# A change to a kernel

A Trainium2 kernel in Tile. Each change is traced through the code before it is run; then its result is given, and at the end why.

## The inputs

From the reference program:

~~~python
D_MODEL = 1024
BATCH = 1
SEQ = 1024
DEPTH = 1
DEC_BATCH = 8
DEC_SEQ = 16
PAST_LEN = 512
CHUNK = 64
MIX_WIDTH = D_MODEL
DN_WIDTH = MIX_WIDTH // 2
DN_HEADS = 4
DN_HEAD_DIM = DN_WIDTH // DN_HEADS
CONV_WIDTH = 4
CONV_CH = 3 * DN_WIDTH
POOL_WIDTH = MIX_WIDTH - DN_WIDTH
POOL_WINDOWS = (2, 4, 8, 16)
POOL_GROUPS = len(POOL_WINDOWS)
POOL_GROUP_DIM = POOL_WIDTH // POOL_GROUPS
POOL_HIST = max(POOL_WINDOWS) - 1
D_FF = 2816
N_IN = 4 * DN_WIDTH + 2 * DN_HEADS + POOL_WIDTH
EPS = 1e-6
kernel_name = "hybrid_deltanet_pool_macaron_step"
_drawn_inputs = setup_inputs
def setup_inputs(seed: int = 0) -> dict:
    key = jax.random.key(seed)
    ks = jax.random.split(key, 24)
    f32 = jnp.float32
    nrm = lambda k, shape, s: jax.random.normal(k, shape, f32) * s
    dt = jnp.exp(jax.random.uniform(ks[10], (DEPTH, DN_HEADS), f32, np.log(1e-3), np.log(1e-1)))
    return {
        "x_prompt": nrm(ks[0], (BATCH, SEQ, D_MODEL), 1.0),
        "x_sample": nrm(ks[1], (DEC_BATCH, DEC_SEQ, D_MODEL), 1.0),
        "state_delta": nrm(ks[2], (DEPTH, DEC_BATCH, DN_HEADS, DN_HEAD_DIM, DN_HEAD_DIM), 0.05),
        "state_conv": nrm(ks[3], (DEPTH, DEC_BATCH, CONV_WIDTH - 1, CONV_CH), 1.0),
        "state_pool": nrm(ks[4], (DEPTH, DEC_BATCH, POOL_HIST, POOL_WIDTH), 1.0),
        "norm_ffn1": 1.0 + nrm(ks[5], (DEPTH, D_MODEL), 0.02),
        "w_ffn1_gate": nrm(ks[6], (DEPTH, D_MODEL, D_FF), D_MODEL ** -0.5),
        "w_ffn1_up": nrm(ks[7], (DEPTH, D_MODEL, D_FF), D_MODEL ** -0.5),
        "w_ffn1_down": nrm(ks[8], (DEPTH, D_FF, D_MODEL), D_FF ** -0.5),
        "norm_mix": 1.0 + nrm(ks[9], (DEPTH, D_MODEL), 0.02),
        "w_in": nrm(ks[11], (DEPTH, D_MODEL, N_IN), D_MODEL ** -0.5),
        "conv_w": nrm(ks[12], (DEPTH, CONV_WIDTH, CONV_CH), CONV_WIDTH ** -0.5),
        "a_log": jnp.log(jax.random.uniform(ks[13], (DEPTH, DN_HEADS), f32, 1.0, 16.0)),
        "dt_bias": dt + jnp.log(-jnp.expm1(-dt)),
        "o_norm": 1.0 + nrm(ks[14], (DEPTH, DN_HEAD_DIM), 0.02),
        "w_pool": nrm(ks[15], (DEPTH, POOL_GROUPS, POOL_GROUP_DIM, POOL_GROUP_DIM), POOL_GROUP_DIM ** -0.5),
        "pool_scale": 1.0 + nrm(ks[16], (DEPTH, POOL_WIDTH), 0.02),
        "w_out": nrm(ks[17], (DEPTH, MIX_WIDTH, D_MODEL), MIX_WIDTH ** -0.5),
        "norm_ffn2": 1.0 + nrm(ks[18], (DEPTH, D_MODEL), 0.02),
        "w_ffn2_gate": nrm(ks[19], (DEPTH, D_MODEL, D_FF), D_MODEL ** -0.5),
        "w_ffn2_up": nrm(ks[20], (DEPTH, D_MODEL, D_FF), D_MODEL ** -0.5),
        "w_ffn2_down": nrm(ks[21], (DEPTH, D_FF, D_MODEL), D_FF ** -0.5),
        "norm_final": 1.0 + nrm(ks[22], (D_MODEL,), 0.02),
    }
def setup_inputs(seed=0):
    import zlib
    import numpy as np
    out = dict(_drawn_inputs(seed))
    spreads = {}
    factors = {'norm_ffn1': 4.562,
     'o_norm': 8.0,
     'pool_scale': 5.667,
     'norm_ffn2': 8.0,
     'norm_final': 2.812}
    for name, (base, spread) in spreads.items():
        noise = np.random.default_rng([zlib.crc32(name.encode()), seed]).standard_normal(out[name].shape)
        drawn = base * np.exp(spread * noise) if base else spread * noise
        out[name] = __import__('jax').numpy.asarray(drawn.astype(out[name].dtype))
    for name, factor in factors.items():
        out[name] = (out[name] * factor).astype(out[name].dtype)
    return out
~~~

## The kernel

This version passes the check below. Parts that the changes do not touch are left out, as marked.

~~~python
from contextlib import ExitStack
import concourse.bass as bass
import concourse.tile as tile
from concourse import mybir
from concourse._compat import with_exitstack
F32 = mybir.dt.float32
F32R = mybir.dt.float32r
AF = mybir.ActivationFunctionType
ALU = mybir.AluOpType
AX = mybir.AxisListType
P = 128
PRIO = 0
D = 1024
KT = D // P
DFF = 2816
NF = DFF // P
SEQ = 1024
NB, NS = 8, 16
TOK = SEQ + NB * NS
# ... lines 20 to 25 stand in the diff
C_E16 = 12 * P
C_IND = C_E16 + 16
C_REC = C_IND + 8
C_END = C_REC + 64
@with_exitstack
def trunk(ctx: ExitStack, tc: tile.TileContext, xin, s0, convst, poolst, cm_in, vec_in, small_in,
          wg1, wu1, wd1, win, wab_in, wpool_in, wout, wg2, wu2, wd2,
          y_out, pdelta, pconv, ppool, sdelta, sconv, spool, x_keep, *g_keep):
    nc = tc.nc
    V, A, G, T, SY = nc.vector, nc.scalar, nc.gpsimd, nc.tensor, nc.sync
    class Products:
        t = 0.0
        def put(self, r, time):
            self.t += time
        def matmul(self, out, lhs, rhs, **k):
            n = 1
            for d in out.shape[1:]:
                n *= d
            self.put(nc.tensor.matmul(out, lhs, rhs, **k),
                     n / 2400 + .003 if lhs.dtype == F32R else max(n, lhs.shape[-1]) / 600)
        def transpose(self, out, lhs, rhs):
            self.put(nc.tensor.transpose(out, lhs, rhs), out.shape[-1] / 1200)
    T = Products()
# ... lines 49 to 55 left out
    def pt(tag, shape=None):
        t = psum.tile([P, 512], F32, tag=tag, name=nm("ps_" + tag))
        return t
# ... lines 59 to 70 left out
    def region(tag, dt=F32):
        return main.tile([P, SIZE[tag]], dt, tag=tag, name=nm(tag))
# ... lines 73 to 75 left out
    def x_new(c):
        X[c] = [region(f"x{c}{i}").rearrange("p (k n) -> p k n", k=KT // 2) for i in range(2)]
# ... lines 78 to 82 left out
    def xk(c, k):
        return X[c][k // 4][:, k % 4, :]
    class Slots:
        def __init__(self):
            self.mem, self.n = {}, {}
        def place(self, t, *items):
            o = 0
            for tag, cols, bufs in items:
                for _ in range(bufs):
                    self.mem.setdefault(tag, []).append(t[:, o:o + cols])
                    o += cols
            assert o <= t.shape[-1], (o, items)
        def get(self, tag, *dims, slot=None):
            ring = self.mem[tag]
            if slot is None:
                slot = self.n.get(tag, 0)
                self.n[tag] = slot + 1
            size = 1
            for d in dims:
                size *= d
            t = ring[slot % len(ring)][:, :size]
            if len(dims) == 2:
                t = t.rearrange("p (a b) -> p a b", a=dims[0])
            if len(dims) == 3:
                t = t.rearrange("p (a b c) -> p a b c", a=dims[0], b=dims[1])
            return t
    W = {}
    pending = []
    def pace(ins, most=1):
        with tc.issue_after(ins):
            for _ in range(min(most, len(pending))):
                pending.pop(0)()
    def weights(raws, splits):
        W.update(raws=raws, splits=splits, i=0)
    def load_unit(src, rows=None, e=None):
        return split_unit(fetch_unit(src, rows), e)
    def fetch_unit(src, rows=None, most=1):
        i = W["i"]
        W["i"] += 1
        m = len(rows) * P if rows else src.shape[-1]
        raw = region(W["raws"][i % len(W["raws"])])[:, :m]
        if rows:
            o = 0
            while o < len(rows):
                n = 1
                while o + n < len(rows) and rows[o + n] == rows[o] + n:
                    n += 1
                ins = SY.dma_start(raw[:, o * P:(o + n) * P], src[:, rows[o] * P:(rows[o] + n) * P]).ins
                o += n
        else:
            ins = SY.dma_start(raw, src).ins
        pace(ins, most)
        return i, raw
    def split_unit(unit, e=None):
        i, raw = unit
        m = raw.shape[-1]
        hi, lo = [region(t, F32R)[:, :m] for t in W["splits"][i % len(W["splits"])]]
        A.copy(hi, raw)
        (e or V).tensor_sub(lo, raw, hi.bitcast(F32))
        return [t.rearrange("p (k c) -> p k c", c=P) for t in (hi, lo)]
# ... lines 143 to 145 left out
    def mm3(out, whi, wlo, mhi, mlo, start, stop):
        T.matmul(out, whi, mhi, start=start, stop=False)
        T.matmul(out, whi, mlo, start=False, stop=False)
        T.matmul(out, wlo, mhi, start=False, stop=stop)
# ... lines 150 to 168 left out
    def rstd_rest(n, accs, r):
        if not isinstance(accs, list):
            accs = [accs]
        at = [min(i, n - P) for i in range(0, n, P)]
        ss = pt("d")[:, :len(at)]
        for i, a in enumerate(at):
            for j, acc in enumerate(accs):
                T.matmul(ss[:, i:i + 1], acc[:, a:a + P], ones[:, 0:1], start=j == 0, stop=j == len(accs) - 1)
        rt = const.tile([P, 4], F32, tag="rt", name=nm("rt"), bufs=3)[:, :len(at)]
        V.tensor_scalar(rt, ss, 1.0 / D, EPS, ALU.mult, ALU.add)
        G.tensor_tensor(rt, rt, mhalf[:, :len(at)], ALU.pow)
        yield
        pr = pt("d")[:, :n]
        for i, a in enumerate(at):
            T.matmul(pr[:, a:a + P], rt[:, i:i + 1].to_broadcast([P, P]), ident, start=True, stop=True)
        A.copy(r, pr)
        return pr
    def rstd_of(c, tmp, r, fast):
        for _ in rstd_parts(c, tmp, r, fast):
            pass
        return r
    def scale_split(c, wi, hi, lo, tiles=range(KT)):
        for k in tiles:
            w = vec[:, wi * 8 + k:wi * 8 + k + 1]
            A.mul(hi[k], xk(c, k), w)
            V.scalar_tensor_tensor(lo[k], xk(c, k), w, hi[k].bitcast(F32), ALU.mult, ALU.subtract)
    def h_tiles(c):
        n = CHUNKS[c][1]
# ... lines 197 to 204 stand in the diff
        def split(name, src):
            t = region(f"B{STEPS.index(name)}", F32R)[:, :8 * N].rearrange("p (s k n) -> p s k n", s=2, k=4)
            A.copy(t[:, 0], src)
            V.tensor_sub(t[:, 1], src, t[:, 0].bitcast(F32))
            op[name] = [[t[:, s, k, :] for k in range(4)] for s in range(2)]
        (l1, l2), (r1, r2) = X[1], X[2]
        for c in (1, 2):
            r = ns.get("r", N)
            for _ in rstd_parts(c, lambda tag: ns.get(tag, 512), r):
                yield
            for k in range(KT):
# ... lines 216 to 270 stand in the diff
            V.tensor_mul(sg, pg, RB)
            A.activation(sg, sg, AF.Silu)
# ... lines 273 to 285 stand in the diff
            A.mul(c3, be, -1.0)
            return c3, sm
        def left_gate(al, g1, g2):
            p1, ga = gs.get("p1", N), pt("b")[:, :N]
            w1 = piece(g1)
            product(al, w1, op["B11"])
            A.copy(p1, al)
            w2 = piece(g2)
            product(ga, w2, op["B21"])
            V.tensor_add(p1, p1, ga)
            A.activation(p1, p1, AF.Silu)
            return p1, w1, w2
        def right_gate(al, sm, g2, c3):
            c2, de = gs.get("c2", N), pt("d")[:, :N]
            product(al, piece(sm), op["T2"], False)
            V.tensor_sub(c2, al, c3)
            product(de, piece(sm, g2), op["B22"])
            V.tensor_add(c2, c2, de)
            A.activation(c2, c2, AF.Silu)
            return c2
        def right_up(f, al, g1, u1, c2, c3):
# ... lines 307 to 317 stand in the diff
        op = {}
        build = operands(wi, op)
        def opening():
            raws = [gs.get("raw", 1024) for _ in range(4)]
            w = [[r[:, i * 512:(i + 1) * 512] for r in raws[2 * f:2 * f + 2] for i in range(2)] for f in range(2)]
            for i, (src, j) in enumerate(((wg, 0), (wu, 0), (wg, 1), (wu, 1))):
                x0[i]()
                SY.dma_start(w[0][j + 2 * (src is wu)], src[0][:, j * 512:(j + 1) * 512])
            SY.dma_start(ident, cm_in[:, :P])
            for src, raw in zip((wg, wu), raws[2:]):
                ins = SY.dma_start(raw, src[1]).ins
            pace(ins, len(pending))
            ps = [(pt("b")[:, :N0], pt("a")[:, :N0]) for _ in range(2)]
            g1, g2, u1, u2 = w[0]
            ws = []
            for i, src in enumerate((g1, u1, g2, u2)):
                scale_split(0, wi, *H, range(2 * i, 2 * i + 1))
                if i % 2 == 0:
                    ws.append(piece(src))
                scale_split(0, wi, *H, range(2 * i + 1, 2 * i + 2))
                if i % 2 == 1:
                    ws.append(piece(src))
                    product(ps[0][0], ws[i - 1], H0[i // 2], i == 1, i == 3)
                    product(ps[0][1], ws[i], H0[i // 2], i == 1, i == 3)
            done = [gated0(f, *ps[f]) for f in range(2)]
# ... lines 343 to 357 left out
        for _ in norm:
            pass
        for f in range(2 if x0 else 0, ahead):
            g1, g2, u1, u2 = load(f)
            pg, pu = pt("b")[:, :N0], pt("a")[:, :N0]
            done = gated0(f, pg, pu)
            product(pg, piece(g1), H0[0], True, False)
            product(pg, piece(g2), H0[1], False, True)
            next(done)
            product(pu, piece(u1), H0[0], True, False)
            next(build, None)
            product(pu, piece(u2), H0[1], False, True)
            next(done)
            next(build, None)
        for _ in build:
            pass
        temps()
        for f in range(ahead, NF):
            g1, g2, u1, u2 = w = load(f)
            c3, sm = fifth(w)
            al = pt("a")[:, :N]
            p1, w1, w2 = left_gate(al, g1, g2)
            pg, pu = pt("b")[:, :N0], pt("c")[:, :N0]
            done = gated0(f, pg, pu)
# ... lines 382 to 393 stand in the diff
        nxt = None
        for f in range(ahead):
            if not nxt:
                w = load(f, 2)
                nxt = w, fifth(w)
            (g1, g2, u1, u2), (c3, sm) = nxt
            al = pt("a")[:, :N]
# ... lines 401 to 445 stand in the diff
        x_new(0)
        x0 = []
        for i in range(2):
            for j in range(2):
                o = i * 4 * N0 + j * 2 * N0
                x0.append(lambda i=i, j=j, o=o: SY.dma_start(
                    X[0][i][:, 2 * j:2 * j + 2, :].rearrange("p k n -> p (k n)"), src[:, o:o + 2 * N0]))
        H = h_tiles(0)
        cs = Slots()
        cs.place(region("A4"), ("sg", N0, 2), ("su", N0, 1), ("rb", N0, 1))
        cs.place(region("A5", F32R), ("go", 2 * N0, 2))
        ns = Slots()
        ns.place(region("A6"), ("nacc", 512, 1), ("nsq", 512, 2))
        RB = cs.get("rb", N0)
        norm = rstd_parts(0, lambda tag: ns.get(tag, 512), RB, True, 4)
        if first:
            for c in (1, 2):
                x_new(c)
                pending.append(lambda c=c: x_dma(c, xin))
        else:
            for t in x0:
                t()
            for c in (1, 2):
                x_dma(c, x_keep, True)
            scale_split(0, wi, *H)
# ... lines 471 to 505 stand in the diff
        n = 2 * CHUNKS[c][1]
        left = list(rows)
        for tag in where:
            t = region(tag, F32R)
# ... lines 510 to 516 stand in the diff
        for i in range(2):
            pending.append(lambda i=i: SY.dma_start(X[c][i].rearrange("p k n -> p (k n)"), dram[:, o + i * n:o + (i + 1) * n]))
    def rest():
        while pending:
# ... lines 521 to 527 stand in the diff
    cm = region("Q")[:, :C_END]
    SY.dma_start(cm, cm_in)
    def cmat(c):
        return cm[:, c:c + P]
    ms.place(region("A4"), ("raw", WIDE, 2), ("ss", 32, 2), ("sss", 32, 2), ("ucar", 60, 1), ("cst", 288, 1))
    ms.place(region("A5"), ("Xs", 768, 1), ("DT", 512, 1), ("MV", 512, 1), ("DTs", P, 1), ("Vns", P, 1))
    ms.place(region("A6"), ("z", WIDE, 1), ("Vc", 64, 1), ("Uc", 64, 1), ("tu", 64, 1), ("wpl", P, 1), ("sso", 1, 8), ("tt", 1, 8),
             ("half", 8, 1), ("small", 8, 1), ("nega", NH, 1), ("cout", 36, 1), ("Xss", 192, 1), ("Vc", 64, 1), ("vn", P, 2),
             ("sc", 120, 2), ("av", 80, 1), ("gm", 32, 1))
    ms.place(region("R2"), ("eglS", 32, 1), ("scout", 288, 1), ("Vcs", 16, 2), ("Ucs", 16, 1), ("tus", 16, 1))
    ms.place(region("R3"), ("big", 1024, 1))
    ms.place(region("B0"), ("k", 640, 1), ("q", 640, 1), ("gate", 640, 2))
    ms.place(region("B6"), ("k", 640, 1), ("q", 640, 1), ("kd", 512, 2), ("r", P, 1), ("rs", P, 1))
    ms.place(region("B1"), ("Vn", 512, 2), ("Tt", 512, 1), ("merge", 512, 1), ("U", 512, 1))
    ms.place(region("B2"), ("U", 512, 1), ("v", 640, 1), ("rstd", 640, 1), ("S", P, 5), ("vns", P, 1))
    ms.place(region("B3", F32R), ("ozh", 640, 1), ("ozl", 640, 1), ("omh", 640, 1), ("oml", 640, 1))
    ms.place(region("B5"), ("vs", 512, 2), ("AT", 512, 2), ("osb", P, 4))
    rb = mt("rstd", 640)
    small = mt("small", 8)
    SY.dma_start(small, small_in)
# ... lines 548 to 569 left out
    R = [mt("big", 512), rb[:, :320], rb[:, 320:]]
    ROWS = ((0, 1, 2, 0), (1, 0, 2, 1))
    def mix_block(blk, hb, extra, zrow):
        chunks = [0] if blk == 0 else [1, 2]
        nu = 4 if blk == 0 else 5
        nt = nu * P
# ... lines 576 to 636 left out
        def project(w, evac):
            whi, wlo = w
            for i, ((o, n), (hi, lo)) in enumerate(zip(offs, H)):
                ps = pt("a")[:, :n]
# ... lines 641 to 654 left out
        def conv_proj(j, h):
            ti = j * 4 + h
            w = load_mix(win[ti], 'qkv'[j])
            raw = mt("raw", WIDE)
# ... lines 659 to 691 left out
        def oz_split(src, hi=None, lo=None, e=None):
            if hi is None:
                hi, lo = mt("ozh", 640), mt("ozl", 640)
# ... lines 695 to 699 left out
        def get(tag, n, *dims):
            return mt(tag, 4, *dims)[:, :n] if n > 1 else mt(tag + "s", 1, *dims)
# ... lines 702 to 765 left out
        def inverse(pw):
            n, Vn, Vc = pw["n"], pw["Vn"], pw["Vc"]
            Xs = get("Xs", n, 192)
# ... lines 769 to 860 left out
        def chain(h, pw, gate):
            n = pw["n"]
            done = []
# ... lines 864 to 902 left out
        def chain_sample(h, pw, gate):
# ... lines 904 to 936 left out
            for j in range(2):
                ps = pt("c")
# ... lines 939 to 956 left out
        def means(g):
            win_ = WINS[g]
            w = load_mix(win[16 + g], 'm')
            raw = mt("raw", WIDE)
# ... lines 961 to 973 left out
            parts = [(raw[:, 0:527].unsqueeze(1), 0, z[:, :512].unsqueeze(1), 512)]
            if blk == 1:
                parts.append((sv, 527, z[:, 512:640].rearrange("p (b t) -> p b t", b=NB), NS))
            for src, base, dst, L in parts:
# ... lines 978 to 984 left out
                sm = cur[:, :, have - L:have]
# ... lines 986 to 992 left out
        def mapped(g, z, wpl):
            for o, n in offs:
                ps = pt("d")[:, :n]
# ... lines 996 to 998 left out
        def part_of(w, h):
# ... lines 1000 to 1032 left out
            if w == "x":
                om[h] = oz_split(mz[h][0][:, :nt], mt("omh", 640), mt("oml", 640), G)
                yield 1.5
            if w == "o":
                oz = oz_split(gt[h][:, :nt])
                yield 1.5
                yield from out_part(h, oz, om[h])
                return 0.5
            if w == "r":
                sq = mt("z", 640)
                for c in (1, 2):
                    rstd_of(c, pair(z2, sq[:, :320], sq[:, 320:]), R[c], True)
                yield 1
        return part_of
    def pair(acc, *sq):
        turn = [0]
        def get(tag):
            if tag == "nacc":
                return acc
            turn[0] += 1
            return sq[turn[0] % 2]
# ... lines 1054 to 1060 stand in the diff
    blocks = {"A": mix_block(0, hb, ahead, lambda g: z2 if g % 2 == 0 else mt("z", WIDE))}
    def second():
        rows = []
        for tag in ("A0", "A1", "A2", "A3", "B4"):
            t = region(tag, F32R)
            rows += [t[:, i * 320:(i + 1) * 320] for i in range(SIZE[tag] // 320)]
        hb = {c: [rows[16 * (c - 1) + 8 * s:16 * (c - 1) + 8 * s + 8] for s in range(2)] for c in (1, 2)}
        for c in (1, 2):
            scale_split(c, 1, *hb[c])
        blocks["B"] = mix_block(1, hb, kept, lambda g: mt("z", WIDE))
        yield 1.5
    kept = {}
    def spill():
        x_dma(0, x_keep, True)
        kept.update(ms_extra(region("x00"), 640))
        xs = region("x01")
        ms.place(xs, ("S8", 1024, 1), ("kds", P, 2), ("vss", P, 2), ("ATs", P, 2), ("Us", P, 2))
# ... lines 1078 to 1087 left out
    after = {n: set() for n in names}
# ... lines 1089 to 1131 left out
    T.t = 0.0
    done, live = {}, {}
    cur = None
    left = list(urgent)
    while left or fill or live or cur:
# ... lines 1137 to 1139 left out
        if cur is None and fill and all(i in done for i in after[fill[0]]):
# ... lines 1141 to 1148 left out
        else:
            raise AssertionError((left[:9], fill[:3]))
        T.t = max(T.t, e[0])
        if e[1] is None:
            e[1] = task(n)
        try:
            lat = next(e[1])
        except StopIteration as stop:
            lat = None
            done[n] = e[0] if stop.value is None else T.t + stop.value * 1.35
        if lat is None:
            if cur and cur[0] == n:
                cur = None
            else:
                del live[n]
        else:
            e[0] = T.t + lat * 1.35
            if cur and cur[0] == n:
                cur[1:] = e
    SY.dma_start(pconv, cout.rearrange("p t j -> p (t j)"))
# ... lines 1169 to 1194 stand in the diff
            x, w = xk(c, k), vec[:, 24 + k:25 + k]
            if k in pool:
                A.mul(x, x, w)
                G.tensor_tensor(x, x, r, ALU.mult)
# ... lines 1199 to 1207 stand in the diff
    r, c = i[:, None], i[None, :]
    same = r // 16 == c // 16
    mats = [r == c, r <= c, r > c, (r <= c) & same, (r > c) & same, same]
    for s in (16, 32, 64):
        mats.append((r // (2 * s) == c // (2 * s)) & (r // s % 2 == 0) & (c // s % 2 == 1))
    out = [m.astype(np.float32) * np.ones((P, P), np.float32) for m in mats]
    out += [-out[5], np.where(out[1] > 0, 0, -1e30).astype(np.float32), np.where(out[3] > 0, 0, -1e30).astype(np.float32)]
    out.append((r % 16 == np.arange(16)[None]).astype(np.float32))
    out.append((r // 16 == np.arange(8)[None]).astype(np.float32))
    rec = np.ones((P, 4, 16), np.float32)
    for g, w in enumerate(WINS):
        for t in range(w):
            rec[:, g, t] = w / min(w, t + 1)
    out.append(rec.reshape(P, 64))
    return np.ascontiguousarray(np.concatenate(out, axis=1))
_OUTS = [("y", (P, KT * TOK)), ("pdelta", (NH, P, P)), ("pconv", (P, 36)), ("ppool", (P, 60)),
         ("sdelta", (NH, P, NB * P)), ("sconv", (P, 12 * NB * 3)), ("spool", (4, P, NB * HIST))]
def kernel(**inputs):
    import numpy as np
    import concourse.bacc as bacc
    from concourse.bass_utils import run_bass_kernel_spmd
    i = {k: np.asarray(v) for k, v in inputs.items()}
    x = np.concatenate([i["x_prompt"].reshape(SEQ, D), i["x_sample"].reshape(NB * NS, D)], axis=0)
# ... lines 1231 to 1237 stand in the diff
    win = cols(np.concatenate([w_in[:, :2048], w_in[:, 2056:]], axis=1))
    wab = w_in[:, 2048:2056].reshape(KT, P, 8).transpose(1, 0, 2).reshape(P, 64)
    vec = np.concatenate(
        [i[n].reshape(KT, P).T for n in ("norm_ffn1", "norm_mix", "norm_ffn2", "norm_final")]
        + [i["conv_w"][0].reshape(4, 12, P).transpose(2, 1, 0).reshape(P, 48)]
        + [i["pool_scale"].reshape(4, P).T, np.full((P, 4), -0.5, np.float32), i["o_norm"].reshape(P, 1)], axis=1)
    small = np.broadcast_to(np.concatenate([i["dt_bias"][0], i["a_log"][0]]), (P, 8))
    wo = i["w_out"][0].reshape(KT, P, D)
    arrays = {
        "xin": xin,
        "s0": i["state_delta"][0].transpose(1, 2, 0, 3).reshape(NH, P, NB * P),
        "convst": i["state_conv"][0].reshape(NB, 3, 12, P).transpose(3, 2, 0, 1).reshape(P, -1),
        "poolst": i["state_pool"][0].reshape(NB, HIST, 4, P).transpose(2, 3, 0, 1).reshape(4, P, -1),
# ... lines 1251 to 1253 left out
        "wg1": cols(i["w_ffn1_gate"][0]), "wu1": cols(i["w_ffn1_up"][0]), "wd1": downs(i["w_ffn1_down"][0]),
        "win": win, "wab": wab,
        "wpool": i["w_pool"][0],
        "wout": np.stack([wo[:NH], wo[:NH - 1:-1]], axis=2).reshape(NH, P, 2, 2, 512).transpose(0, 3, 1, 2, 4).reshape(KT, P, D),
        "wg2": cols(i["w_ffn2_gate"][0]), "wu2": cols(i["w_ffn2_up"][0]), "wd2": downs(i["w_ffn2_down"][0]),
    }
    arrays = {"in_" + k: np.ascontiguousarray(v) for k, v in arrays.items()}
    nc = bacc.Bacc("TRN2", target_bir_lowering=False, num_devices=1, dynamic_dma_scratch_size=4096)
# ... lines 1262 to 1268 stand in the diff
    r = {k: np.asarray(r["out_" + k]) for k, _ in _OUTS}
    y = np.empty((TOK, D), np.float32)
    for o, n in CHUNKS:
        y[o:o + n] = r["y"][:, o * KT:(o + n) * KT].reshape(P, KT, n).transpose(2, 1, 0).reshape(n, D)
    return (
        y[:SEQ].reshape(1, SEQ, D),
        np.ascontiguousarray(y[SEQ:]).reshape(NB, NS, D),
        r["pdelta"].reshape(1, 1, NH, P, P),
        np.ascontiguousarray(r["pconv"].reshape(P, 12, 3).transpose(2, 1, 0)).reshape(1, 1, 3, 1536),
        np.ascontiguousarray(r["ppool"].reshape(P, 4, HIST).transpose(2, 1, 0)).reshape(1, 1, HIST, 512),
        np.ascontiguousarray(r["sdelta"].reshape(NH, P, NB, P).transpose(2, 0, 1, 3)).reshape(1, NB, NH, P, P),
        np.ascontiguousarray(r["sconv"].reshape(P, 12, NB, 3).transpose(2, 3, 1, 0)).reshape(1, NB, 3, 1536),
        np.ascontiguousarray(r["spool"].reshape(4, P, NB, HIST).transpose(2, 3, 0, 1)).reshape(1, NB, HIST, 512),
    )
~~~

## The check

Each version is built for the chip and then run in the instruction-level simulator with its race detector on. The run must end, and the outputs must be finite and agree with the reference within bounds. A version can fail by a data race, a semaphore race, a deadlock, NaN or inf, wrong values, a read of memory that it has not written, or a refusal by the build. The simulator fills memory that was never written with NaN and refuses most reads of bytes that still belong to an earlier tile. Tile gives a tile its slot at its first write; tiles of one tag take their slots in the order in which the code first writes them, while other ready work may be reordered; a deadlock over slots is found when the kernel is built. The race detector takes semaphore waits and drains, with what follows from them, as order. Queue order serves between TensorE's matmuls and transposes, except in the row-tile case below; on another engine it does not order a compute instruction's write after an earlier compute instruction's read, whatever the distance. It also counts as data races, when nothing orders them, two engines on one PSUM bank and 32-partition quadrant, reads included; two matmuls from different row tiles of one tiling mode into one bank and quadrant; and two Pool instructions in which different Q7 cores both read or both write the same 16 partitions, the cores being counted from each operand's start partition. A wait on an engine's compute instruction covers its earlier compute instructions. Most reads of SBUF or PSUM bytes last written under another tensor's name are refused, padding included.

## Change 1, to the kernel above

~~~diff
--- before.py
+++ after.py
@@ -20,6 +20,8 @@
 NH = 4
 EPS = 1e-6
 CHUNKS = [(0, 512), (512, 320), (832, 320)]
+GROUPS = [(0, 4), (4, 3), (7, 4)]
+ORDER = [2 * i + j for p, n in GROUPS for j in range(2) for i in range(p, p + n)]
 HIST = 15
 WINS = (2, 4, 8, 16)
 C_ID, C_TRI, C_STRIL, C_TRIS, C_STRILS, C_BLK, C_M16, C_M32, C_M64, C_NBLK, C_LOW, C_LOWS = [i * P for i in range(12)]
@@ -197,8 +199,52 @@
         t = [region(f"A{i}", F32R).rearrange("p (k n) -> p k n", n=n) for i in range(4)]
         return [[t[2 * j + k // 4][:, k % 4, :] for k in range(KT)] for j in range(2)]
     STEPS = "B11 B21 T2 T1 T3 T4 B22".split()
+    DOWN = "T1 B11 B21 T2 B22 T3 T4".split()
     N = CHUNKS[1][1]
     N0 = CHUNKS[0][1]
+    class Blocks:
+        def __init__(self, ring):
+            self.gs, self.ring, self.n = Slots(), ring, 0
+        def piece(self, *src, more=None):
+            m = src[0].shape[-1]
+            t = region(self.ring[self.n % len(self.ring)], F32R)
+            self.n += 1
+            hi, lo = t[:, :m], t[:, 512:512 + m]
+            if len(src) == 2:
+                t = self.gs.get("s", m)
+                G.tensor_add(t, *src)
+                src = [t]
+            src = src[0]
+            if more:
+                G.tensor_add(more[0], src, more[1])
+            A.copy(hi, src)
+            V.tensor_sub(lo, src, hi.bitcast(F32))
+            return [x.rearrange("p (k c) -> p k c", c=P) for x in (hi, lo)]
+        def product(self, ps, w, hs, start=True, stop=True):
+            (whi, wlo), (hhi, hlo) = w, hs
+            for k in range(len(hhi)):
+                T.matmul(ps, whi[:, k, :], hhi[k], start=start and k == 0, stop=False, skip_group_check=True)
+                T.matmul(ps, whi[:, k, :], hlo[k], start=False, stop=False, skip_group_check=True)
+                T.matmul(ps, wlo[:, k, :], hhi[k], start=False, stop=stop and k == len(hhi) - 1, skip_group_check=True)
+    def combine(l1, l2, r1, r2, put):
+        put("B11", l1)
+        V.tensor_sub(l1, l1, r1)
+        yield
+        put("T1", l1)
+        yield
+        put("B21", l2)
+        V.tensor_sub(r1, r2, r1)
+        yield
+        put("B22", r2)
+        yield
+        V.scalar_tensor_tensor(r2, l1, -1.0, r2, ALU.mult, ALU.subtract)
+        put("T2", r2)
+        yield
+        put("T3", r1)
+        yield
+        V.scalar_tensor_tensor(l2, r2, -1.0, l2, ALU.mult, ALU.subtract)
+        put("T4", l2)
+        yield
     def operands(wi, op):
         ns = Slots()
         ns.place(region("B6"), ("nacc", 512, 1), ("nsq", 512, 2), ("r", 512, 1))
@@ -216,55 +262,37 @@
                 V.scalar_tensor_tensor(xk(c, k), xk(c, k), vec[:, wi * 8 + k:wi * 8 + k + 1], r, ALU.mult, ALU.mult)
                 if k % 4 == 3:
                     yield
-        split("B11", l1)
-        V.tensor_sub(l1, l1, r1)
-        yield
-        split("T1", l1)
-        yield
-        split("B21", l2)
-        V.tensor_sub(r1, r2, r1)
-        yield
-        split("B22", r2)
-        yield
-        V.scalar_tensor_tensor(r2, l1, -1.0, r2, ALU.mult, ALU.subtract)
-        split("T2", r2)
-        yield
-        split("T3", r1)
-        yield
-        V.scalar_tensor_tensor(l2, r2, -1.0, l2, ALU.mult, ALU.subtract)
-        split("T4", l2)
-        yield
+        yield from combine(l1, l2, r1, r2, split)
     def gate_up(wi, wg, wu, gk, H, RB, cs, ahead, norm, x0=None):
-        gs, ring = Slots(), [0]
-        def piece(*src, more=None):
-            t = region(f"O{ring[0] % 7}", F32R)
-            ring[0] += 1
-            hi, lo = t[:, :512], t[:, 512:]
-            if len(src) == 2:
-                t = gs.get("s", 512)
-                G.tensor_add(t, *src)
-                src = [t]
-            src = src[0]
-            if more:
-                G.tensor_add(more[0], src, more[1])
-            A.copy(hi, src)
-            V.tensor_sub(lo, src, hi.bitcast(F32))
-            return [x.rearrange("p (k c) -> p k c", k=4) for x in (hi, lo)]
-        def product(ps, w, hs, start=True, stop=True):
-            for k in range(4):
-                (whi, wlo), (hhi, hlo) = w, hs
-                T.matmul(ps, whi[:, k, :], hhi[k], start=start and k == 0, stop=False, skip_group_check=True)
-                T.matmul(ps, whi[:, k, :], hlo[k], start=False, stop=False, skip_group_check=True)
-                T.matmul(ps, wlo[:, k, :], hhi[k], start=False, stop=stop and k == 3, skip_group_check=True)
+        bl = Blocks([f"O{i}" for i in range(7)])
+        gs, piece, product = bl.gs, bl.piece, bl.product
         def load(f, most=1):
             raws = gs.get("raw", 1024), gs.get("raw", 1024)
             SY.dma_start(raws[0], wg[f])
             pace(SY.dma_start(raws[1], wu[f]).ins, most)
             return [r[:, i * 512:(i + 1) * 512] for r in raws for i in range(2)]
-        def keep(f, c, go, src):
-            A.copy(go[:, 0], src)
-            G.tensor_sub(go[:, 1], src, go[:, 0].bitcast(F32))
-            SY.dma_start(gk[c][f].rearrange("p (s n) -> p s n", s=2), go.bitcast(F32))
+        rows, sums = {}, []
+        def gated(f, c, t):
+            q, i = f // 2, 2 * (c - 1) + f % 2
+            if f < ahead:
+                SY.dma_start(gk[1][q][:, i * N:(i + 1) * N], t)
+                return
+            rows.setdefault(q, {})[i] = t
+            if len(rows[q]) < 4:
+                return
+            def put(name, src):
+                j = DOWN.index(name)
+                go = gs.get("go", 2, N)
+                A.copy(go[:, 0], src)
+                (V if name[0] == "B" else G).tensor_sub(go[:, 1], src, go[:, 0].bitcast(F32))
+                SY.dma_start(gk[2][q - ahead // 2][j].rearrange("p (s n) -> p s n", s=2), go.bitcast(F32))
+            sums.append(combine(*[rows[q][i] for i in range(4)], put))
+        def step():
+            while sums:
+                try:
+                    return next(sums[0])
+                except StopIteration:
+                    sums.pop(0)
         H0 = [[H[s][4 * i:4 * i + 4] for s in range(2)] for i in range(2)]
         def gated0(f, pg, pu):
             sg, su, go = cs.get("sg", N0), cs.get("su", N0), cs.get("go", 2, N0)
@@ -273,13 +301,15 @@
             yield
             V.tensor_mul(su, pu, RB)
             V.tensor_mul(sg, sg, su)
-            keep(f, 0, go, sg)
+            A.copy(go[:, 0], sg)
+            G.tensor_sub(go[:, 1], sg, go[:, 0].bitcast(F32))
+            SY.dma_start(gk[0][f].rearrange("p (s n) -> p s n", s=2), go.bitcast(F32))
             yield
         def temps():
-            gs.place(region("x10"), ("p1", N, 2), ("c2", N, 2))
-            gs.place(region("x11"), ("c3", N, 2), ("sum", 512, 1))
-            for i in range(2):
-                gs.place(region(f"x2{i}", F32R), ("go1", 2 * N, 1), ("go2", 2 * N, 1))
+            gs.place(region("x10"), ("p1", N, 4))
+            gs.place(region("x11"), ("c2", N, 4))
+            gs.place(region("x20", F32R), ("go", 2 * N, 2))
+            gs.place(region("x21"), ("c3", N, 2), ("sum", 512, 1))
         def fifth(w):
             be, sm, c3 = pt("c")[:, :N], gs.get("sum", 512), gs.get("c3", N)
             product(be, piece(w[2], w[3], more=(sm, w[0])), op["T1"])
@@ -307,11 +337,11 @@
             product(al, piece(g1, u1), op["T3"], False)
             V.tensor_sub(c3, c3, al)
             V.tensor_mul(c2, c2, c3)
-            keep(f, 2, gs.get("go2", 2, N), c2)
+            gated(f, 2, c2)
         def left_up(f, al, w4, p1):
             product(al, w4, op["T4"], False)
             V.scalar_tensor_tensor(p1, al, -1.0, p1, ALU.mult, ALU.mult)
-            keep(f, 1, gs.get("go1", 2, N), p1)
+            gated(f, 1, p1)
         gs.place(region("Q"), ("raw", 1024, 1), ("s", 512, 2))
         for i in range(4):
             gs.place(region(f"R{i}"), ("raw", 1024, 1))
@@ -382,12 +412,16 @@
             product(pg, w1, H0[0], True, False)
             product(pg, w2, H0[1], False, True)
             next(done)
+            step()
             c2 = right_gate(al, sm, g2, c3)
+            step()
             product(pu, piece(u1), H0[0], True, False)
+            step()
             right_up(f, al, g1, u1, c2, c3)
             w4 = piece(u2)
             product(pu, w4, H0[1], False, True)
             next(done)
+            step()
             left_up(f, al, w4, p1)
         yield
         last = None
@@ -401,45 +435,152 @@
             p1, _, _ = left_gate(al, g1, g2)
             if last:
                 left_up(last[0], last[1], piece(last[2]), last[3])
+            step()
             c2 = right_gate(al, sm, g2, c3)
+            step()
             if f + 1 < ahead:
                 w = load(f + 1, 2)
                 nxt = w, fifth(w)
             right_up(f, al, g1, u1, c2, c3)
             last = f, al, u2, p1
+            step()
         left_up(last[0], last[1], piece(last[2]), last[3])
-    class Down:
-        def __init__(self, c, wd, home):
-            self.c, self.home = c, home
+    def down0(wd, parts, beside, done):
+        weights(("R0", "R1", "R2"), (("O4", "O5"), ("O6", "O0"), ("O1", "O2")))
+        units = []
+        for j, (home, ask, most) in enumerate(parts):
             fs = list(home)
-            cuts = [(i, fs[i:i + 8]) for i in range(0, NF, 8)]
-            self.units = []
-            for ds in [(0, 1)] + [(d,) for d in range(2, KT)]:
-                self.units += [(d, *cut) for cut in cuts for d in ds]
-            self.next = ((wd[d], cut) for d, _, cut in self.units)
-            self.raw = [fetch_unit(*next(self.next), 0) for _ in W["raws"]]
-        def run(self, beside, done, most=1):
-            c, home, ps = self.c, self.home, {}
-            n = CHUNKS[c][1]
-            beside = iter(beside)
-            for d, at, cut in self.units:
-                whi, wlo = split_unit(self.raw.pop(0))
-                for src in self.next:
-                    self.raw.append(fetch_unit(*src, most))
-                    break
-                if d not in ps:
-                    ps[d] = pt("d")[:, :n]
-                for i, f in enumerate(cut):
-                    mm3(ps[d], whi[:, i, :], wlo[:, i, :], home[f][:, :n], home[f][:, n:], at + i == 0, at + i == NF - 1)
+            at = sum(len(p[0]) for p in parts[:j])
+            cuts = [(i, fs[i:i + 8]) for i in range(0, len(fs), 8)]
+            for d in range(0, KT, 2):
+                pair = (d, d + 1)
+                both = d in (0, KT - 2)
+                us = [(e, i, cut) for i, cut in cuts for e in pair] if both else [(e, i, cut) for e in pair for i, cut in cuts]
+                units += [(j, e, at + i, i, cut, both) for e, i, cut in us]
+        todo = iter(units)
+        def more(most):
+            for j, d, o, i, cut, both in todo:
+                raw.append(fetch_unit(wd[d][:, o * P:(o + len(cut)) * P], most=most))
+                return
+        raw, ps, now = [], {}, -1
+        for _ in W["raws"]:
+            more(0)
+        left = list(units)
+        while left:
+            u = [left.pop(0)]
+            j, d, o, i, cut, both = u[0]
+            if both:
+                u.append(left.pop(0))
+            if j != now:
+                parts[j][1]()
+                now = j
+            home, _, most = parts[j]
+            ws = {}
+            for _, d, *_ in u:
+                ws[d] = split_unit(raw.pop(0))
+                more(most)
+                if i == 0:
+                    ps[d] = pt("d")[:, :N0]
+            for k, f in enumerate(cut):
+                for d, (whi, wlo) in ws.items():
+                    mm3(ps[d], whi[:, k, :], wlo[:, k, :], home[f][:, :N0], home[f][:, N0:], i + k == 0, i + k == len(home) - 1)
+            for d in ws:
                 next(beside, None)
-                if at + len(cut) == NF:
-                    V.scalar_tensor_tensor(xk(c, d), ps[d], 0.5, xk(c, d), ALU.mult, ALU.add)
-                    if done:
+                next(beside, None)
+                if i + len(cut) == len(home):
+                    V.scalar_tensor_tensor(xk(0, d), ps[d], 0.5, xk(0, d), ALU.mult, ALU.add)
+                    if j == len(parts) - 1 and done:
                         done(d)
-            for _ in beside:
-                pass
-    SPLITS = (("O1", "O2"), ("O3", "O4"), ("O5", "O6"))
-    AHEAD = 9
+        for _ in beside:
+            pass
+    def down12(wd, gk, op0, beside, done):
+        bl = Blocks(["O3", "O4", "O0", "O1", "O2"])
+        gs, piece, product = bl.gs, bl.piece, bl.product
+        for tag in ("R0", "R1", "O5", "O6"):
+            gs.place(region(tag), ("raw", 1024, 1))
+        gs.place(region("R2"), ("p1", N, 2), ("c3", N, 1))
+        def temps(tag):
+            for t in ("s", "sum"):
+                gs.mem.pop(t, None)
+            gs.mem["c3"] = gs.mem["c3"][:1]
+            gs.place(region(tag), ("s", 512, 2), ("sum", 512, 1), ("c3", N, 1))
+        ops = {0: op0}
+        def ask(g, tags):
+            q, n = GROUPS[g]
+            op = ops[g] = {}
+            for j, (name, tag) in enumerate(zip(DOWN, tags)):
+                t = region(tag, F32R)
+                op[name] = [[t[:, (2 * k + s) * N:(2 * k + s + 1) * N] for k in range(n)] for s in range(2)]
+                for k in range(n):
+                    pending.append(lambda t=t, j=j, k=k: SY.dma_start(
+                        t[:, 2 * k * N:2 * (k + 1) * N].bitcast(F32), gk[2][q - AHEAD // 2 + k][j]))
+        def load(g, d, most):
+            q, n = GROUPS[g]
+            o, m = 2 * q * P, n * P
+            raws = gs.get("raw", 2 * m), gs.get("raw", 2 * m)
+            SY.dma_start(raws[0], wd[d][:, o:o + 2 * m])
+            pace(SY.dma_start(raws[1], wd[d + 4][:, o:o + 2 * m]).ins, most)
+            return [r[:, i * m:(i + 1) * m] for r in raws for i in range(2)]
+        def fifth(g, d, w):
+            be, sm, c3 = pt("c")[:, :N], gs.get("sum", w[0].shape[-1]), gs.get("c3", N)
+            product(be, piece(w[2], w[3], more=(sm, w[0])), ops[g]["T1"], True, False)
+            A.mul(c3, be, -0.5)
+            G.tensor_add(xk(2, d + 4), xk(2, d + 4), c3)
+            return be, sm
+        def add(c, d, ps, by=0.5):
+            V.scalar_tensor_tensor(xk(c, d), ps, by, xk(c, d), ALU.mult, ALU.add)
+        def ended(g, c, d):
+            if g == len(GROUPS) - 1 and done:
+                done(c, d)
+        def left_low(g, d, al, a22):
+            product(al, piece(a22), ops[g]["T4"], False)
+            add(1, d + 4, al, -0.5)
+            ended(g, 1, d + 4)
+        temps("Q")
+        units = [(g, d) for g in range(len(GROUPS)) for d in range(4)]
+        nxt = last = None
+        ask(1, ["A5", "A0", "A1", "A2", "A3", "A4", "A6"])
+        for u, (g, d) in enumerate(units):
+            if not nxt:
+                w = load(g, d, 6)
+                nxt = w, fifth(g, d, w)
+            (a11, a12, a21, a22), (be, sm) = nxt
+            op = ops[g]
+            al, ga, p1 = pt("a")[:, :N], pt("b")[:, :N], gs.get("p1", N)
+            product(al, piece(a11), op["B11"])
+            A.mul(p1, al, 0.5)
+            G.tensor_add(xk(1, d), xk(1, d), p1)
+            product(ga, piece(a12), op["B21"])
+            next(beside, None)
+            if last:
+                left_low(*last)
+            if u == 4:
+                ask(2, [f"B{i}" for i in range(7)])
+            product(al, piece(sm), op["T2"], False)
+            add(1, d, ga)
+            ended(g, 1, d)
+            add(2, d, al)
+            product(be, piece(sm, a12), op["B22"], False)
+            add(2, d, be)
+            ended(g, 2, d)
+            next(beside, None)
+            if u + 1 < len(units):
+                g2, d2 = units[u + 1]
+                if g2 == 2 and g == 1:
+                    temps("A5")
+                w = load(g2, d2, 6 if g2 == 0 else 10)
+                if g2 != g:
+                    rest()
+                nxt = w, fifth(g2, d2, w)
+            product(al, piece(a11, a21), op["T3"], False)
+            add(2, d + 4, al, -0.5)
+            ended(g, 2, d + 4)
+            next(beside, None)
+            last = g, d, al, a22
+        left_low(*last)
+        for _ in beside:
+            pass
+    AHEAD = 8
     def half_step(wi, wg, wu, gk):
         first = wi == 0
         src = xin if first else x_keep
@@ -471,35 +612,42 @@
         run = gate_up(wi, wg, wu, gk, H, RB, cs, AHEAD, norm, x0 if first else None)
         next(run)
         homes.clear()
-        rows = list(range(AHEAD, NF)) + list(range(AHEAD))
-        fetch(1, gk, rows[:18], *[f"A{i}" for i in range(6)])
+        fetch(0, gk[0], ORDER[:14], *[f"A{i}" for i in range(7)])
         for _ in run:
             pass
-        fetch(1, gk, rows[18:], "A6", "B0")
-    def downs(wd, gk, src, done=lambda c: None, after=lambda c: ()):
-        weights(("R1", "R2", "R0"), SPLITS)
-        rows = list(range(NF))
-        d1 = Down(1, wd, homes[1])
-        x_new(1)
-        fetch_x(1, src)
         rest()
-        fetch(0, gk, rows[:14], *[f"B{i}" for i in range(1, 7)], "x20", "x21")
-        d1.run((), done(1))
+    def downs(wd, gk, src, done0=None, after=lambda c: (), done12=None):
+        op0, stage = {}, []
+        def first():
+            for q in range(AHEAD // 2):
+                t = region(f"x{1 + q // 2}{q % 2}")
+                SY.dma_start(t, gk[1][q])
+                stage.append([t[:, i * N:(i + 1) * N] for i in range(4)])
+            for i, name in enumerate(DOWN):
+                t = region(f"B{i}", F32R)
+                op0[name] = [[t[:, (2 * k + s) * N:(2 * k + s + 1) * N] for k in range(4)] for s in range(2)]
+        def sums():
+            for q in range(AHEAD // 2):
+                def put(name, src):
+                    hi, lo = [op0[name][s][q] for s in range(2)]
+                    A.copy(hi, src)
+                    V.tensor_sub(lo, src, hi.bitcast(F32))
+                yield from combine(*stage[q], put)
+        home = dict(homes[0])
+        homes.clear()
+        second = {f: None for f in ORDER[14:]}
+        def ask():
+            fetch(0, gk[0], ORDER[14:], "A0", "A1", "A2", "A3")
+            second.update(homes[0])
+            for c in (1, 2):
+                x_new(c)
+                fetch_x(c, src)
+        down0(wd, [(home, first, 0), (second, ask, 2)], sums(), done0)
         rest()
-        fetch(0, gk, rows[14:], "A0", "A1", "A2", "A3")
-        d0 = Down(0, wd, homes[0])
-        fetch(2, gk, rows[:4], "B0")
-        d0.run(after(1), done(0), 2)
-        rest()
-        fetch(2, gk, rows[4:], "B1", "B2", "B3", "B4", "B5")
-        d2 = Down(2, wd, homes[2])
-        x_new(2)
-        fetch_x(2, src)
-        for _ in range(4):
-            pending.pop(0)()
-        d2.run(after(0), done(2), 4)
-        for _ in after(2):
-            pass
+        down12(wd, gk, op0, iter(after(0)), done12)
+        ends = [iter(after(c)) for c in (2, 1)]
+        while ends:
+            ends = [e for e in ends if next(e, e) is not e]
     homes = {}
     def fetch(c, gk, rows, *where):
         out = homes.setdefault(c, {})
@@ -510,7 +658,7 @@
             for i in range(min(SIZE[tag] // n, len(left))):
                 f = left.pop(0)
                 out[f] = t[:, i * n:(i + 1) * n]
-                pending.append(lambda f=f: SY.dma_start(out[f].bitcast(F32), gk[c][f]))
+                pending.append(lambda f=f: SY.dma_start(out[f].bitcast(F32), gk[f]))
         assert not left
     def fetch_x(c, dram):
         o, n = CHUNKS[c][0] * KT, KT // 2 * CHUNKS[c][1]
@@ -521,7 +669,7 @@
             pending.pop(0)()
     half_step(0, wg1, wu1, g_keep)
     downs(wd1, g_keep, xin)
-    weights(("R1", "R0", "O0"), SPLITS)
+    weights(("R0", "R1", "O5"), (("O2", "O3"), ("O4", "O6"), ("O0", "O1")))
     ms = Slots()
     mt = ms.get
     WIDE = HIST + 512 + NB * (HIST + NS)
@@ -1054,7 +1202,7 @@
         return get
     hb = {0: h_tiles(0)}
     scale_split(0, 1, *hb[0])
-    rstd_of(0, pair(mt("raw", 512), mt("raw", 512), mt("Xs", 512)), R[0], False)
+    rstd_of(0, pair(mt("raw", 512), mt("raw", 512), mt("z", 512)), R[0], False)
     ahead = region("B4")
     z2 = ahead[:, 1536:]
     ahead = ms_extra(ahead, 512)
@@ -1169,26 +1317,29 @@
     SY.dma_start(sconv, scout.rearrange("p t b j -> p (t b j)"))
     SY.dma_start(ppool, ucar.rearrange("p g t -> p (g t)"))
     half_step(2, wg2, wu2, g_keep)
-    nt = Slots()
-    nt.place(region("Q"), ("nacc", 512, 1), ("nsq", 512, 1), ("r", 512, 2))
+    nt = {}
     squares = {}
-    def square(c):
-        def add(d):
-            n = CHUNKS[c][1]
-            t = nt.get("nsq" if d else "nacc", n)
-            A.activation(t, xk(c, d), AF.Square)
-            if not d:
-                squares[c] = t
-            elif c == 2 and d == KT - 1:
-                squares[c] = [squares[c], t]
-            else:
-                V.tensor_add(squares[c], squares[c], t)
-        return add
+    def square(c, d):
+        n = CHUNKS[c][1]
+        if not squares:
+            nt[0] = Slots()
+            nt[0].place(region("R3"), ("nacc", 512, 1), ("nsq", 512, 1))
+        if c and 1 not in nt:
+            nt[1] = nt[2] = Slots()
+            nt[1].place(region("A0"), ("nacc", N, 2), ("nsq", N, 4))
+        t = nt[c].get("nsq" if c in squares else "nacc", n)
+        A.activation(t, xk(c, d), AF.Square)
+        if c not in squares:
+            squares[c] = [t]
+        elif c and d == KT - 1:
+            squares[c].append(t)
+        else:
+            V.tensor_add(squares[c][0], squares[c][0], t)
     def final(c):
         o, n = CHUNKS[c]
-        r = nt.get("r", n)
-        last = c == 2
+        last = c > 0
         pool = (2, 5) if last else (1, 4, 7)
+        r = nt[c].get("nsq", n)
         pr = yield from rstd_rest(n, squares[c], r)
         yield
         for k in range(KT):
@@ -1199,9 +1350,8 @@
             else:
                 V.scalar_tensor_tensor(x, x, w, pr if last else r, ALU.mult, ALU.mult)
             (A if last and k in pool else SY).dma_start(y_out[:, o * KT + k * n:o * KT + (k + 1) * n], x)
-            if not last:
-                yield
-    downs(wd2, g_keep, x_keep, square, final)
+            yield
+    downs(wd2, g_keep, x_keep, lambda d: square(0, d), final, square)
 def _const():
     import numpy as np
     i = np.arange(P)
@@ -1231,7 +1381,7 @@
     xT = x.T.reshape(KT, P, TOK)
     xin = np.concatenate([xT[:, :, o:o + n].transpose(1, 0, 2).reshape(P, KT * n) for o, n in CHUNKS], axis=1)
     def downs(w):
-        return w.reshape(NF, P, KT, P).transpose(2, 1, 0, 3).reshape(KT, P, NF * P)
+        return w.reshape(NF, P, KT, P)[ORDER].transpose(2, 1, 0, 3).reshape(KT, P, NF * P)
     def cols(w):
         return w.reshape(KT, P, -1, P).transpose(2, 1, 0, 3).reshape(-1, P, KT * P)
     w_in = i["w_in"][0]
@@ -1262,7 +1412,9 @@
     args = [nc.dram_tensor(k, v.shape, mybir.dt.from_np(v.dtype), kind="ExternalInput").ap() for k, v in arrays.items()]
     args += [nc.dram_tensor("out_" + k, s, F32, kind="ExternalOutput").ap() for k, s in _OUTS]
     args.append(nc.dram_tensor("x_keep", (P, KT * TOK), F32, kind="Internal").ap())
-    args += [nc.dram_tensor(f"g_keep{c}", (NF, P, 2 * n), F32, kind="Internal").ap() for c, (_, n) in enumerate(CHUNKS)]
+    n0, n = CHUNKS[0][1], CHUNKS[1][1]
+    args += [nc.dram_tensor(f"g_keep{i}", shape, F32, kind="Internal").ap()
+             for i, shape in enumerate([(NF, P, 2 * n0), (4, P, 4 * n), (NF // 2 - 4, 7, P, 2 * n)])]
     with tile.TileContext(nc) as tc:
         trunk(tc, *args)
     r = run_bass_kernel_spmd(nc, [arrays], core_ids=[0]).results[0]
~~~

### Trace

1. Hunks in order.
 - Constants: `GROUPS` and `ORDER`, a new order of the 22 DFF tiles.
 - Helpers: `DOWN`, class `Blocks` (tags `O*`) and the generator `combine`.
 - `gate_up`: `gated`, `step` and `temps`, on x10, x11, x20 and x21, with outputs to gk[0], gk[1], gk[2].
 - Loops: `step()` calls added to both.
 - `Down` is replaced by `down0` (A0..A6, R0..R2, PSUM "d") and `down12` (R0, R1, O5, O6, R2, Q, A0..A6, B0..B6, PSUM "a", "b", "c").
 - `half_step`, `downs`, `fetch`: new prefetch plan through `pending`.
 - Mixer: split tags and one scratch tag.
 - Final norm: `nt` on R3 and A0.
 - Host: rows of w_down permuted by `ORDER`; three g_keep tensors.

2. `ORDER`. GROUPS (0,4), (4,3), (7,4) give 0,2,4,6,1,3,5,7, then 8,10,12,9,11,13, then 14,16,18,20,15,17,19,21: 22 distinct tiles. `load` in `down12` takes `o = 2 * q * P`, width 2m, and splits it into evens and odds. For g=1, o=1024 and m=384, so columns 8..13 of the permuted order. This agrees with the host's `[ORDER]`.

3. Is the down algebra right? `rows[q][i]` with `i = 2*(c-1)+f%2` gives l1=even c1, l2=odd c1, r1=even c2, r2=odd c2. `combine` is the removed text of `operands` unchanged. Chunk 1 rows d get .5·(a11·B11) + .5·(a12·B21). Chunk 2 rows d get `al` after T2 plus `be`. Rows d+4 of chunk 2 get `-0.5*be` and `-0.5*al` after T3, and those of chunk 1 get `-0.5*al` after T4. The gate path has the same signs (`c3 = -be`, `p1 = -al`), so the algebra holds.

4. Could a slot of p1 be overwritten while its sum is unfinished? First loop: the pair 8,9 is complete at the end of f=9. `step()` runs four times at f=10 and four at f=11, and `combine` needs seven. Slot 0 comes again at f=12. The tail is tighter: pair 20,21 gets three steps at f=0 and three at f=1. At f=2 `A.copy(p1, al)` overwrites slot 0, which is l1 of that pair. The seventh step reads only r2 and l2, in slot 1, and l1 was last read when T2 was formed. c2 for f=2 overwrites r1 after that seventh step. No live value is lost.

5. Sizes. x10: 4·320=1280, the size of an X half. x20: two go of 640=1280. x21: 640+512=1152. R2 in `down12`: 640+320=960 of at least 1024. Q: 1024+512+320=1856 of at least 2048. An op with n=3 takes 1920 columns in an A region, and n=4 takes 2560 in B, equal to `8 * N` used by `split`. These fit.

6. First prefetch: `fetch(0, gk[0], ORDER[:14], ...A0..A6)` stands after `next(run)`, when every `gated0` has been traced. A tile holds 2048//1024=2 rows, and seven tiles hold 14. A6 carries a mixer layout summing to 2031 columns, consistent with 2048. `rest()` after the second phase issues whatever is left in `pending`, so part 0 of `down0` reads rows whose DMAs are all in the program. `pending` is then empty.

7. Part 0 of `down0`: cuts are 8 and 6, 8 output tiles, so 16 units. `next(beside, None)` twice each gives 32, against 4·7=28 yields of `sums`. `op0` and the stage tiles are finished in part 0, before `x_new` takes x10..x21 again.

8. Part 1 of `down0`, `(second, ask, 2)`. At its first trip `parts[j][1]()` calls `ask`, which runs `fetch(0, gk[0], ORDER[14:], "A0", "A1", "A2", "A3")`: four new tiles and eight lambdas appended to `pending`, then four more from `fetch_x`. No DMA is traced there, and no `rest()` follows in `ask`. Who writes the eight rows before they are read? Only `pace`, through `more(most)`.

9. Counting those pops. Units of part 1 with d=0,1 have `both` true, so u holds two units. For each, `ws[d] = split_unit(raw.pop(0))` then `more(most)` with most=2. `more` makes one `fetch_unit`, whose `pace(ins, most)` pops `min(2, len(pending))`. Two calls pop 4: rows 14, 16 (A0) and 18, 20 (A1). Then `for k, f in enumerate(cut)` runs over all eight rows, as the only cut of part 1 has length 8. At k=4, f=15, `mm3` reads `home[f][:, :N0]`, the A2 tile, whose DMA is still in `pending`. The same holds for 17, 19 and 21.

10. Could an earlier write serve? `region("A2", F32R)` makes a fresh tile, and the data of part 0 belongs to the previous A2 tile. Tile derives dependencies in traced order, so the later DMA is ordered after this read, not before it. `rest()` in `downs` comes only after `down0` returns. The read has no writer, on every schedule.

11. Remaining places. `ask(1, ...)` in `down12` is flushed before `fifth` of group 1. `ask(2, ...)` comes after the last T4 use of op0 and is flushed before `fifth` of group 2. A0 is taken by `square` only at group 2, after B11 of group 1 is last read at u=7. R3: 512+512=1024. These close.

12. Weighing. One fault stands: part 1 reads A2 and A3 rows before their loads are traced, as only 4 of 8 prefetches are popped. It is met in the first `downs`, deterministically. It should appear as a read of a tile with no writer; a build-time stop over the tile's missing slot is the lesser alternative.

Verdict before the run: it reads memory that it has not written, or goes out of bounds (chance of passing: 4 in 100).

### Result

The version read memory that it had not written, or went out of bounds.

~~~text
RuntimeError: Attempt to read data for sbuf tensor A2_483_5191 (id: 314) accessed memory that's potentially conflicting with
  - A2_318_3588 (line 74, id: 189)
~~~

## Trying a fix

Steps 8 to 10 found it. `A2_483_5191` is the A2 tile taken by `ask`, read by `mm3` before its queued loads are traced; `A2_318_3588`, from `main.tile` at line 74, is an earlier A2 tile still owning the bytes. All eight row loads must precede `mm3`, so `ask` has to flush them.

~~~diff
--- before.py
+++ after.py
@@ -639,4 +639,5 @@
         def ask():
             fetch(0, gk[0], ORDER[14:], "A0", "A1", "A2", "A3")
+            rest()
             second.update(homes[0])
             for c in (1, 2):
~~~

`rest()` now traces the eight row loads of A0 to A3 ahead of the first `mm3` of part 1, after every part 0 read of those regions. The four x loads are queued afterwards and are flushed before `down12`. The loads wait only for work already traced, so no slot cycle is expected. Hidden risks remain: `be` is read while its group has `stop=False`, and the new down products round differently. Chance of passing: 83 in 100.

The patched version passed the check.

The pass confirms that flushing the eight row loads in `ask` closes the fault and that the check finds no second one behind it; the patched version was not run on a chip. The patch cures: each row now has its load traced before its product. It gives up only the pacing of those eight loads through `more(most)`. Groups 1 and 2 of `down12` already have their `rest()`, and the run refused neither the early read of `be` nor the new rounding.

## Why change 1 failed

The check's rule decides: most reads of bytes last written under another tensor's name are refused, this `mm3` read among them. Before the change, distance protected these lines. `Down` read rows 14 to 21 only from its second cut on; at two pops per unit, six of their loads were traced by the third unit, which needs rows 14 and 15, and all eight before the third cut.

A chip would be harmed (not run): by the code no load of rows 15, 17, 19 and 21 precedes their first matmuls, which would multiply whatever A2 and A3 held.

The trace in hindsight. Step 9 decided it: four pops against eight rows read in one cut, first missing row 15 in A2. The message agrees with that count and with step 10's answer that no earlier write could serve. Recounted, the 14 prefetched rows, the 16 units and 28 yields of part 0 and the three steps per trip in the tail hold. Steps 5 and 6 lean on `SIZE`, which is left out, with region widths inferred from other placements. The trace named no second fault, and the pass of the patched version agrees with the closures of steps 4, 7 and 11.

To carry over. Where loads are queued as closures and popped a few per later fetch, find, for each row, the first product that reads it, and check that the pops traced before that product include the row's load. Do this again for each part whose loop order or `most` differs.
